# A change to a kernel

A Trainium2 kernel in raw Bass. Each change is traced through the code before it is run; then its result is given, and at the end why.

## The inputs

From the reference program:

~~~python
D_MODEL = 1024
BATCH = 1
SEQ = 1024
DEPTH = 1
GRID_W = 64
CTX_LEN = 256
HEAD_DIM = 64
A_HEADS = 4
A_KV_HEADS = 2
A_WIDTH = A_HEADS * HEAD_DIM
A_KV_WIDTH = A_KV_HEADS * HEAD_DIM
HY_WIDTH = 256
HY_ORDER = 2
HY_IN = (HY_ORDER + 1) * HY_WIDTH
HY_BANDS = 16
HY_EMB_DIM = 1 + 2 * HY_BANDS
HY_HIDDEN = 64
HY_FILTER_CH = 2 * HY_ORDER * HY_WIDTH
HY_FAST_DECAY = 0.3
HY_SLOW_DECAY = 1.5
HY_TARGET = 1e-2
D_HEADS = 4
D_VALUE_DIM = 2 * HEAD_DIM
D_WIDTH = D_HEADS * D_VALUE_DIM
D_QK_WIDTH = D_HEADS * 2 * HEAD_DIM
MIX_WIDTH = A_WIDTH + HY_WIDTH + D_WIDTH
IN_SPLITS = (A_WIDTH, A_WIDTH + A_KV_WIDTH, A_WIDTH + 2 * A_KV_WIDTH, A_WIDTH + 2 * A_KV_WIDTH + HY_IN, A_WIDTH + 2 * A_KV_WIDTH + HY_IN + D_QK_WIDTH, A_WIDTH + 2 * A_KV_WIDTH + HY_IN + 2 * D_QK_WIDTH)
IN_WIDTH = A_WIDTH + 2 * A_KV_WIDTH + HY_IN + 2 * D_QK_WIDTH + D_WIDTH
D_FF = 2816
ROPE_THETA = 10000.0
Q_BLOCK = 128
EPS = 1e-6
BLK = 128
NEG_INF = -1e30
SWA_WINDOW = 128
A_Q_HEADS = 4
def setup_inputs(seed=0):
    out = dict(first_inputs(seed))
    for name, value in second_inputs(seed + 1).items():
        if name != "x":
            out[name + "_2"] = value
    return out
def setup_inputs(seed=0):
    import zlib
    import numpy as np
    out = dict(_drawn_inputs(seed))
    spreads = {}
    factors = {'norm1_g': 7.293,
     'norm2_g': 5.349,
     'qn_a': 8.0,
     'kn_a': 8.0,
     'qn_d': 8.0,
     'kn_d': 8.0,
     'lam_q1': 8.0,
     'lam_k1': 8.0,
     'lam_q2': 8.0,
     'lam_k2': 8.0,
     'hy_conv_b': 3.788,
     'hy_fb3': 4.727,
     'hy_freq': 8.0,
     'g_out': 5.864,
     'ffn_conv_b': 8.0,
     'sinks_2': 64.0,
     'rel_bias_2': 7.745,
     'mla_q_norm_2': 8.0,
     'mla_kv_norm_2': 8.0,
     'b_route_group_2': 27.206,
     'b_route_expert_2': 21.636}
    for name, (base, spread) in spreads.items():
        noise = np.random.default_rng([zlib.crc32(name.encode()), seed]).standard_normal(out[name].shape)
        drawn = base * np.exp(spread * noise) if base else spread * noise
        out[name] = jnp.asarray(drawn.astype(out[name].dtype))
    for name, factor in factors.items():
        out[name] = (out[name] * factor).astype(out[name].dtype)
    return out
~~~

## The kernel

This version passes the check below. Parts that the changes do not touch are left out, as marked.

~~~python
import numpy as np
import concourse.bass as bass
from concourse import mybir
F32 = mybir.dt.float32
U32 = mybir.dt.uint32
ALU = mybir.AluOpType
ACT = mybir.ActivationFunctionType
AX = mybir.AxisListType
MUL, ADD, SUB, MAX = ALU.mult, ALU.add, ALU.subtract, ALU.max
T = 1024
EPS = 1e-6
MAGIC = 12582912.0
# ... lines 13 to 15 left out
PCOLS = [("g1n", 8), ("g2n", 8), ("bmod", 48), ("c", 16), ("hcw", 18), ("hcb", 6), ("fcw", 66), ("fcb", 22),
# ... lines 17 to 19 left out
CCOLS = [("ident", 128), ("ones", 128), ("o1024", 128), ("o256", 128), ("o128", 128), ("blk64", 128),
# ... lines 21 to 23 left out
    at, out = 0, {}
# ... lines 25 to 41 left out
M_S = M_P + NP_
# ... lines 43 to 46 left out
        self.nc, self.e, self.name, self.at = nc, e, name, at
# ... lines 48 to 50 left out
    def step(self, *events):
        self.n += 1
        self.newest = (self.sem, self.n)
        for event in events:
            self.at[event] = self.newest
        return self.sem, 1
    def last(self):
        return self.newest
    def wait_ge(self, sem, n):
        if self.passed.get(sem.name, 0) < n:
            self.passed[sem.name] = n
            self.e.wait_ge(sem, n)
class Turns:
    def __init__(self, nc, engine, name, n):
        self.engine, self.sems, self.counts, self.i = engine, [nc.alloc_semaphore(f"{name}{k}") for k in range(n)], [0] * n, 0
# ... lines 66 to 91 left out
def build(nc, X, out):
    arena = nc.alloc_sbuf_tensor("arena", [128, TOTAL], F32)
    psum = nc.alloc_psum_tensor("ps", [128, 8, 512], F32)
    vt, st, gt, dma = nc.vector, nc.scalar, nc.gpsimd, nc.sync
    at = {}
    V, A, G, P, S = (Engine(nc, e, n, at) for e, n in ((vt, "dve"), (st, "act"), (gt, "pool"), (nc.tensor, "pe"), (dma, "sp")))
    LD = Turns(nc, S, "sp_dma", 12)
    GD = Turns(nc, G, "gather", 16)
    def sb(off, n, p0=0, p1=128):
        assert off + n <= TOTAL
        return arena[p0:p1, off:off + n]
    def con(name, p0=0, p1=128):
        o, n = CO[name]
        return sb(M_C + o, n, p0, p1)
    def par(name, i=None, p0=0, p1=128):
        o, n = PO[name]
        return sb(M_P + o, n, p0, p1) if i is None else sb(M_P + o + i, 1, p0, p1)
# ... lines 109 to 111 left out
    def bk(b, n=512, p0=0, p1=128, off=0):
        return psum[p0:p1, b, off:off + n]
    mm, turn, ident = nc.tensor.matmul, nc.tensor.transpose, con("ident")
# ... lines 115 to 120 left out
    held, bank = {b: [] for b in range(8)}, {}
    def claim(*banks):
        for b in banks:
            for event in held[b]:
                P.wait_ge(*(yield event))
            held[b] = []
# ... lines 127 to 137 left out
    def wat(n):
        return M_WR + (n % NWR) * WSZ
    def wready(n):
        return wsem[n % NWR], 16 * (n // NWR + 1)
    def sp_weights(a, b):
        for n in range(a, b):
            name, i = plan[n]
            if n >= NWR:
                S.wait_ge(*(yield ("w", n - NWR)))
            dma.dma_start(out=sb(wat(n), X[name].shape[2], 0, X[name].shape[1]), in_=X[name][i]).then_inc(wsem[n % NWR], 16)
    BIG = M_BIG
    MOD = M_S
    AMUL = M_S + 96
    AMUL2 = M_S + 112
    HT = M_HT
    HC = BIG + 29120
    modv = sb(MOD, 96).rearrange("p (c k j) -> p c k j", c=6, j=2)
    sc = par("c").rearrange("p (k j) -> p k j", j=2)
    KF = BIG
    PM = BIG + 8192
    UF = BIG + 8192
    YF = BIG + 12288
    VX = BIG + 16384
    TMP = BIG + 22528
    FW3 = BIG + 31168
    BI, RN = FW3 + 1024, FW3 + 1536
    DEC = VX + 4096
    A1 = TMP + 2048
    A2 = A1 + 1024
    H1 = TMP + 5500
    SQ0, RS0 = VX, [VX + 1024, VX + 2560, VX + 1024]
    FAS = [BIG, BIG + 2048]
    kf = sb(KF, 8192).rearrange("p (d k o c) -> p d k o c", d=4, k=4, o=2)
    uf = sb(UF, 4096).rearrange("p (d k c) -> p d k c", d=4, k=4)
    yf = sb(YF, 4096).rearrange("p (d k c) -> p d k c", d=4, k=4)
# ... lines 173 to 186 stand in the diff
        P.wait_ge(*(yield ("cons",)))
        P.wait_ge(*(yield ("macc", i)))
        for c in range(2):
            ins = mm(bk(7, 1, off=c), sb(macc[i] + c * 128, 128), con("ones")[:, 0:1], True, True)
        ins.then_inc(*P.step(("modp", i)))
        held[7] = [("mod", i)]
    def dve_mod_first():
        b = par("bmod")[:, 0:16].rearrange("p (a u) -> p a u", u=1).broadcast_to([128, 16, 2])
        V.wait_ge(*(yield ("modp", 7)))
        vt.tensor_tensor(sb(MOD, 32).rearrange("p (a j) -> p a j", j=2), bk(6, 32).rearrange("p (a j) -> p a j", j=2), b, ADD).then_inc(*V.step(("mod", 7)))
    def dve_mod_bias(i):
        to = sb(MOD + 4 * i, 4).rearrange("p (a j) -> p a j", j=2)[:, :, 0]
        V.wait_ge(*(yield ("modp", i)))
        vt.tensor_tensor(to, bk(7, 2), par("bmod")[:, 2 * i:2 * i + 2], ADD).then_inc(*V.step(("mod", i)))
    def dve_mod_sums(i):
        V.wait_ge(*(yield ("silu",)))
        V.wait_ge(lmod, 16 * (i - 7))
        if i > 9:
            V.wait_ge(*(yield ("modp", i - 2)))
        a = sb(macc[i], 256)
        vt.tensor_scalar(a, sb(WM, 256), sc[:, 0, 0:1], None, MUL).then_inc(*V.step())
        for k in range(1, 8):
            vdone()
            vt.scalar_tensor_tensor(a, sb(WM + k * 256, 256), sc[:, k, 0:1], a, MUL, ADD).then_inc(*V.step(*([("macc", i)] if k == 7 else [])))
    def act_rsqrt(y, x, ready, done):
        A.wait_ge(*(yield ready))
        st.activation(y, x, ACT.Ln).then_inc(*A.step())
        adone()
        st.activation(y, y, ACT.Exp, scale=-0.5).then_inc(*A.step(done))
    def dve_newton(y, x, w):
        vt.scalar_tensor_tensor(w, x, -0.5, y, MUL, MUL).then_inc(*V.step())
        vdone()
        vt.tensor_tensor(w, w, y, MUL).then_inc(*V.step())
        vdone()
        vt.scalar_tensor_tensor(y, w, 1.5, y, ADD, MUL).then_inc(*V.step())
    norms0 = [(HT, 0, 512, 1024, 4), (HT, 512, 512, 1024, 4), (HC, 0, 256, 256, 1)]
    def pe_normalise(q):
        b, n = 4 + q % 2, norms0[q][2]
        yield from claim(b)
        P.wait_ge(*(yield ("cons",)))
        for k in range(8):
            P.wait_ge(*(yield ("square", q, k)))
            mm(bk(b, n), con("o1024"), sb(SQ0 + k % 2 * 512, n), k == 0, k == 7).then_inc(*P.step(("sumsq", q, k)))
        held[b] = [("nx", q)]
    def dve_mean_square(q):
        src, c0, n, width, parts = norms0[q]
        V.wait_ge(*(yield ("sumsq", q, 7)))
# ... lines 234 to 252 left out
    def pe_spectrum(tag, n, even, odd, width, late=None):
        P.wait_ge(*wready(n))
        wc = wat(n)
# ... lines 256 to 268 left out
    def act_spectrum(tag, prev, width, E0):
        for s in range(2):
# ... lines 271 to 273 left out
            st.activation(sb(E0 + s * 512, width), bk(2 * s + 1, width), ACT.Copy).then_inc(*A.step(("oddcopy",) + tag + (s,)))
# ... lines 275 to 279 left out
            vt.tensor_tensor(dst(2 * s), e, o, ADD).then_inc(*V.step())
            if s:
                vt.tensor_tensor(dst(3), o, e, SUB).then_inc(*V.step(("split",) + tag + (s,)))
            else:
                vt.tensor_tensor(dst(1), e, o, SUB).then_inc(*V.step(("split",) + tag + (s,)))
    def sp_front():
        LD.ready()
        dma.dma_start(out=sb(M_P, NP_), in_=X["params"]).then_inc(*LD.turn(("params",)))
        yield from sp_weights(0, 1)
        LD.ready()
        dma.dma_start(out=sb(M_C, NC_), in_=X["cons"]).then_inc(*LD.turn(("cons",)))
        yield from sp_weights(1, 2)
        for k in range(4):
            LD.ready()
            dma.dma_start(out=sb(HT + k * 2048, 2048), in_=X["xT"][:, k * 2048:(k + 1) * 2048]).then_inc(*LD.turn(("x", k)))
        LD.ready()
        dma.dma_start(out=sb(FW3, 1024), in_=X["fw3"]).then_inc(*LD.turn(("fw3",)))
        LD.ready()
        dma.dma_start(out=sb(HC, 2048), in_=X["cT"]).then_inc(*LD.turn(("cx",)))
        yield from sp_weights(2, 4)
        LD.ready()
        dma.dma_start(out=sb(DEC, 2048), in_=X["dec"][0]).then_inc(*LD.turn(("dec",)))
        LD.ready()
        dma.dma_start(out=sb(BI, 512), in_=X["hbias"]).then_inc(*LD.turn(("bi",)))
        yield from sp_weights(4, nth["win_a"][0])
    def pe_l1(j):
        P.wait_ge(*(yield ("abs", j)))
        for d in range(2):
            ins = mm(bk(7), con("ones"), sb(FAS[j % 2] + 1024 + d * 512, 512), j == 0 and d == 0, j == 7 and d == 1)
        ins.then_inc(*P.step(("l1", j)))
    def pe_front():
        n = nth["cz"][0]
        P.wait_ge(*(yield ("params",)))
        P.wait_ge(*wready(n))
        for h in range(2):
# ... lines 315 to 330 stand in the diff
        P.wait_ge(*(yield ("fw3",)))
        for j in range(8):
            b = 2 * (j % 2)
            yield from claim(b, b + 1)
            for d in range(2):
                ins = mm(bk(b + d), sb(H1 + j * 128, 128, 0, 65), sb(FW3 + d * 512, 512, 0, 65), True, True)
# ... lines 337 to 343 stand in the diff
        held[7] = [("rn",)]
    def pe_kf(kt):
        P.wait_ge(*(yield ("pm", 7)))
        yield from pe_spectrum((2, kt), nth["cf"][kt], lambda k, s: sb(PM + k * 1024 + s * 512, 512),
                               lambda k, s: sb(PM + (4 + k) * 1024 + s * 512, 512), 512)
    def act_kf(kt):
        yield from act_spectrum((2, kt), (2, kt - 1) if kt else None, 512, FW3)
    def dve_kf(kt):
        col = [kf[:, d, kt].rearrange("p o c -> p (o c)") for d in range(4)]
        yield from dve_spectrum((2, kt), 512, lambda d: col[d], FW3)
        vdone()
        for d in range(4):
            vt.tensor_tensor(col[d], col[d], sb(RN, 512), MUL).then_inc(*V.step())
        vdone()
        V.wait_ge(*(yield ("bi",)))
        for d in range(2):
            vt.tensor_tensor(col[d], col[d], sb(BI, 512), ADD).then_inc(*V.step(("kf", kt)))
    def dve_sine(f, b, brow, q):
        a, n = sb(A1, 1024, 0, 64), sb(A2, 1024, 0, 64)
        V.wait_ge(*(yield f))
        vt.tensor_scalar(a, psum[0:64, b:b + 2, :].rearrange("p a b -> p (a b)"), par(brow, 0, 0, 64), par("freq", 0, 0, 64),
                         ADD, MUL).then_inc(*V.step(("sine", q)))
        vdone()
        vt.tensor_scalar(n, a, float(1 / (2 * np.pi)), MAGIC, MUL, ADD).then_inc(*V.step())
        vdone()
        vt.tensor_scalar(n, n, -MAGIC, None, ADD).then_inc(*V.step())
        c1 = 6.28125
        c2 = float(np.float32(2 * np.pi - c1))
        c2 = float(np.float32(round(c2 * 2 ** 20) / 2 ** 20))
        c3 = 2 * np.pi - c1 - c2
        for cc in (c1, c2, c3):
            vdone()
            vt.scalar_tensor_tensor(a, n, -cc, a, MUL, ADD).then_inc(*V.step())
        vdone()
        vt.tensor_scalar(a, a, 3.1415925, -3.1415925, ALU.min, MAX).then_inc(*V.step(("arg", q)))
    def dve_front():
# ... lines 380 to 387 left out
        for j in range(8):
# ... lines 389 to 393 left out
            for d in range(2):
                vt.tensor_tensor(fv[:, d], bk(b + d).rearrange("p (o c) -> p o c", o=2),
                                 sb(DEC + j * 256, 256).rearrange("p (u c) -> p u c", u=1).broadcast_to([128, 2, 256]),
# ... lines 397 to 405 left out
            if j == 2:
                yield from dve_normalise(2)
            if j == 6:
                yield from dve_scales()
        for k in range(1, 8, 2):
            xx = sb(HT + k * 1024, 1024)
            vt.tensor_scalar(xx, xx, sb(AMUL + 2 * k, 1), modv[:, 0, k, 0:1], MUL, ADD).then_inc(*V.step(("h", 1)))
        V.wait_ge(*(yield ("l1", 7)))
        vt.tensor_scalar(sb(RN, 512), bk(7), EPS, None, ADD).then_inc(*V.step(("rn",)))
        vdone()
        vt.reciprocal(sb(RN, 512), sb(RN, 512)).then_inc(*V.step())
    def dve_scales():
        yield from dve_mod_first()
        am = sb(AMUL, 16).rearrange("p (k j) -> p k j", j=2)
        vdone()
        vt.tensor_scalar(am, modv[:, 1], 1.0, None, ADD).then_inc(*V.step())
        vdone()
        vt.tensor_tensor(am, am, par("g1n").rearrange("p (k u) -> p k u", u=1).broadcast_to([128, 8, 2]), MUL).then_inc(*V.step(("am",)))
        vdone()
        V.wait_ge(*(yield ("normed_pool", 1)))
    def dve_context():
        V.wait_ge(*(yield ("normed_pool", 2)))
        for k in range(8):
            xx = sb(HC + k * 256, 256)
            vt.tensor_scalar(xx, xx, sb(AMUL + 2 * k + 1, 1), modv[:, 0, k, 1:2], MUL, ADD).then_inc(*V.step(("hc",)))
    def act_squares(q, k0, k1):
        src, c0, n, width, parts = norms0[q]
        for k in range(k0, k1):
            A.wait_ge(*(yield ("x", k * parts // 8) if parts > 1 else ("cx",)))
            if q or k > 1:
                A.wait_ge(*(yield ("sumsq", q - (k < 2), (k - 2) % 8)))
            st.activation(sb(SQ0 + k % 2 * 512, n), sb(src + k * width + c0, n), ACT.Square).then_inc(*A.step(("square", q, k)))
    def act_front():
        A.wait_ge(*(yield ("params",)))
# ... lines 440 to 453 stand in the diff
            A.wait_ge(*(yield ("decay", j)))
# ... lines 455 to 460 stand in the diff
        A.wait_ge(*(yield ("normed", 1)))
        A.wait_ge(*(yield ("normed_pool", 1)))
        for k in range(0, 8, 2):
            xx = sb(HT + k * 1024, 1024)
            st.activation(xx, xx, ACT.Identity, bias=modv[:, 0, k, 0:1], scale=sb(AMUL + 2 * k, 1)).then_inc(*A.step(("h", 0)))
    def pool_front():
        for q in range(3):
            yield from pool_normalise(q)
    CVS = [TMP, TMP + 1026]
    CWS = [TMP + 2052, TMP + 3076]
    YH = TMP + 4096
    vx = sb(VX, 6144).rearrange("p (x j c) -> p x j c", x=3, j=8)
    ta = sb(TMP, 4096).rearrange("p (n k c) -> p n k c", n=4, k=4)
    yh = sb(YH, 2048).rearrange("p (j c) -> p j c", j=8)
    def hybank(f):
        return 6 - 2 * (f % 2)
    def pe_hy_turn(f):
        cw = sb(CWS[f % 2], 1024).rearrange("p (s e) -> p e s", e=2)
        P.wait_ge(*(yield ("conv3", f)))
        for e in range(2):
            b = hybank(f) + e
            yield from claim(b)
            for s in range(4):
                ins = turn(bk(b, 128, off=s * 128), cw[:, e, s * 128:(s + 1) * 128], ident)
            ins.then_inc(*P.step(("hyturn", f, e)))
            held[b] = [("hytok", f, e)]
    def act_hy_turn(f):
        for e in range(2):
            A.wait_ge(*(yield ("hyturn", f, e)))
            st.activation(vx[:, f // 2, 4 * e:4 * e + 4, (f % 2) * 128:(f % 2) * 128 + 128],
                          bk(hybank(f) + e).rearrange("p (a c) -> p a c", a=4), ACT.Copy).then_inc(*A.step(("hytok", f, e)))
    conv_in = [vx[:, 0], vx[:, 0]]
    conv_out = [vx[:, 0], yh]
    conv_x = [vx[:, 1], vx[:, 2]]
# ... lines 495 to 504 left out
    def pe_inverse(o, i):
# ... lines 506 to 509 left out
        for t in range(4):
# ... lines 511 to 513 left out
            for s in range(2):
                ins = mm(bk(b, 256), sb(wat(n) + t * 256 + s * 128, 128), yf[:, 2 * e + s, kt], kt == s == 0, kt == 3 and s == 1)
# ... lines 516 to 559 left out
    def pe_hy_proj(f):
# ... lines 561 to 565 left out
        for tc in range(2):
            for k in range(8):
                ins = mm(bk(b + tc), sb(wat(n) + k * 256 + f % 2 * 128, 128), sb(HT + k * 1024 + tc * 512, 512), k == 0, k == 7)
        ins.then_inc(*P.step(("hyproj", f), *([("w", n)] if f % 2 else [])))
        held[b] = held[b + 1] = [("hycopy", f)]
# ... lines 571 to 583 left out
    def act_hy_copy(f):
# ... lines 585 to 588 left out
        st.activation(sb(CVS[f % 2] + 1, 1024).rearrange("p (a b) -> p a b", a=2), psum[:, b:b + 2, :], ACT.Copy).then_inc(*A.step(("hycopy", f)))
# ... lines 590 to 605 left out
    def dve_conv3(f):
# ... lines 607 to 611 left out
        vt.tensor_scalar(to, sb(CV, 1024), par("hcw", f), par("hcb", f), MUL, ADD).then_inc(*V.step())
        vdone()
        vt.scalar_tensor_tensor(to, sb(CV + 1, 1024), par("hcw", 6 + f), to, MUL, ADD).then_inc(*V.step())
        vdone()
        vt.scalar_tensor_tensor(to, sb(CV + 2, 1024), par("hcw", 12 + f), to, MUL, ADD).then_inc(*V.step(("conv3", f)))
# ... lines 617 to 673 left out
    def pe_qkv():
        projb, sumb, rotb = ring([0, 1, 2, 3]), ring([4, 5]), ring([6])
        P.wait_ge(*(yield ("hc",)))
        for i in range(NJ + 3):
            if i < NJ:
# ... lines 679 to 682 left out
                for k in range(8):
                    if kind == "k":
                        x = sb(HC + k * 256, size) if c0 < 0 else sb(HT + k * 1024 + c0, size)
                        ins = mm(bk(b, size), sb(wat(n) + k * 256 + col, 128), x, k == 0, k == 7)
                    else:
                        x = sb(HC + k * 256 + g * 128, 128) if g < 2 else sb(HT + k * 1024 + (g - 2) * 128, 128)
                        ins = mm(bk(b, size), x, sb(wat(n) + k * 256 + col, size), k == 0, k == 7)
# ... lines 690 to 692 left out
            if is_qk(i - 1):
# ... lines 694 to 698 left out
                mm(bk(b, size), con("blk64"), sb(SC + t % 2 * 512, size), True, True).then_inc(*P.step(("qss", i - 1)))
                held[b] = [("qx", i - 1)]
            if is_rope(i - 3):
# ... lines 702 to 706 left out
                mm(bk(b, size), con("rot"), sb(SC + 3072 + t % 3 * 512, size), True, True).then_inc(*P.step(("qrot", i - 3)))
# ... lines 708 to 712 left out
        mm(bk(7, 2), con("ones", 0, 64), sb(M_S + 120, 2, 0, 64), True, True).then_inc(*P.step(("lamp",)))
        held[7] = [("lame",)]
    def act_qkv():
        A.wait_ge(*(yield ("convd", 1, 3, 1)))
        A.wait_ge(*(yield ("prod_pool", 1, 3)))
        for i in range(NJ + 1):
            if i < NJ:
# ... lines 720 to 722 left out
                if kind == "v":
                    st.activation(sb(dst, size), bk(b, size), ACT.Copy).then_inc(*A.step(("qv", i)))
# ... lines 725 to 734 left out
    def dve_qkv():
        vdone()
        vt.tensor_tensor(sb(M_S + 120, 2, 0, 64), par("lam", None, 0, 64)[:, 0:2], par("lam", None, 0, 64)[:, 2:4], MUL).then_inc(*V.step(("lamq",)))
        V.wait_ge(*(yield ("rope",)))
        V.wait_ge(*(yield ("prod_pool", 1, 3)))
        for i in range(NJ + 3):
            if is_qk(i - 1):
# ... lines 742 to 750 left out
                vt.scalar_tensor_tensor(to, bk(bank[("proj", i - 1)], size), par(g, 0), y, MUL, MUL).then_inc(*V.step(("qn", i - 1)))
# ... lines 752 to 768 left out
        vt.tensor_tensor(sb(AMUL2, 8), sb(AMUL2, 8), par("g2n"), MUL).then_inc(*V.step(("am2",)))
# ... lines 770 to 782 left out
    PTS = [BIG + 31168, BIG + 31168 + 1280, wat(nth["wout"][2]), wat(nth["wout"][3])]
# ... lines 784 to 819 left out
    def pe_turn(i, j, ttb):
        P.wait_ge(*(yield ("exp", i, 1) if units[i][0] == "a" else ("comb", i)))
        for g in range(3):
            b = next(ttb)
            yield from claim(b)
            for k in range(4 * g, min(10, 4 * g + 4)):
                ins = turn(bk(b, 128, off=k % 4 * 128), prob(i, j)[:, k * 128:k * 128 + 128], ident)
# ... lines 827 to 843 left out
        held[b] = [("yt4", i) if kind == "a" else ("y", i)]
    def pe_back(i, ttb):
# ... lines 846 to 849 left out
        turn(bk(b, 128), sb(YA, 128), ident).then_inc(*P.step(("back", i)))
        held[b] = [("y", i)]
    def pe_features(qt, ttb):
        y = YTK + qt % 2 * 1024
        P.wait_ge(*(yield ("yn", qt)))
        for h2 in range(2):
            b = next(ttb)
            yield from claim(b)
            for k in range(4):
                ins = turn(bk(b, 128, off=k * 128), sb(y + (4 * h2 + k) * 128, 128), ident)
# ... lines 860 to 880 left out
    def act_turn(i, j):
        x = side_of[i, j]
        for g in range(3):
# ... lines 884 to 887 left out
            st.activation(probt(i, j, g * 512, n), bk(bank[("turn", i, j, g)], n), ACT.Copy).then_inc(*A.step(("pt", i, j, g)))
    def act_yt4(i):
# ... lines 890 to 894 left out
        st.activation(sb(YA, 128), bk(bank[("val", i)], 128), ACT.Copy).then_inc(*A.step(("yt4", i)))
# ... lines 896 to 900 left out
    def act_norm(qt, k):
# ... lines 902 to 909 left out
        if k == 5:
            for h2 in range(2):
                A.wait_ge(*(yield ("feat", qt, h2)))
                b = bank[("feat", qt, h2)]
                for k in range(4):
# ... lines 915 to 918 left out
                    st.activation(to, bk(b, 128, off=k * 128), ACT.Copy, scale=par("gout", f)).then_inc(*A.step(("yt", qt, h2)))
# ... lines 920 to 1003 left out
    def pe_column_sum(tile, ready, done, tc, f):
# ... lines 1005 to 1007 left out
        mm(bk(6 + tc), con("o1024"), tile, f == 0, f == 7).then_inc(*P.step(done))
# ... lines 1009 to 1012 left out
    def pe_wout():
        banks = ring(range(6))
        P.wait_ge(*(yield ("yt", 7, 1)))
        for tc, f in halves:
# ... lines 1017 to 1020 left out
            for k in range(8):
                ins = mm(bk(b), sb(wat(n) + k * 256 + f % 2 * 128, 128), sb(YT + k * 1024 + tc * 512, 512), k == 0, k == 7)
# ... lines 1023 to 1061 left out
    def pe_glu():
        gate, lin = ring([0, 1, 2, 3]), ring([4, 5, 6, 7])
        for f in range(22):
            n = nth["wup"][f]
            for which, banks, done in ((0, gate, "gcopy"), (1, lin, "glu")):
                b = next(banks)
                next(banks)
                for tc in range(2):
# ... lines 1070 to 1072 left out
                    for k in range(8):
                        ins = mm(bk(b + tc), sb(wat(n) + k * 256 + which * 128, 128), sb(HT + k * 1024 + tc * 512, 512), k == 0, k == 7)
# ... lines 1075 to 1077 left out
    def act_glu():
        A.wait_ge(*(yield ("gluedge",)))
        for f in range(22):
# ... lines 1081 to 1085 left out
            st.activation(sb(CV + 1, 1024).rearrange("p (a b) -> p a b", a=2), psum[:, b:b + 2, :], ACT.Copy).then_inc(*A.step(("gcopy", f)))
            A.wait_ge(*(yield ("gconv", f)))
            st.activation(gg, gg, ACT.Gelu_apprx_tanh).then_inc(*A.step(("gelu", f)))
    def dve_glu():
# ... lines 1090 to 1092 left out
        for f in range(22):
            gg = sb(GB + f * 1024, 1024)
            V.wait_ge(*(yield ("gcopy", f)))
            vt.tensor_scalar(gg, sb(CV, 1024), par("fcw", f), par("fcb", f), MUL, ADD).then_inc(*V.step())
            vdone()
            vt.scalar_tensor_tensor(gg, sb(CV + 1, 1024), par("fcw", 22 + f), gg, MUL, ADD).then_inc(*V.step())
            vdone()
            vt.scalar_tensor_tensor(gg, sb(CV + 2, 1024), par("fcw", 44 + f), gg, MUL, ADD).then_inc(*V.step(("gconv", f)))
# ... lines 1101 to 1105 left out
    def pe_down():
        P.wait_ge(*(yield ("glu", 21)))
        banks = ring(range(8))
        for d in range(8):
            bs = [next(banks), next(banks)]
            for hh in range(2):
                n = nth["wdn"][2 * d + hh]
                P.wait_ge(*wready(n))
                for tc in range(2):
                    if hh == 0:
                        yield from claim(bs[tc])
                    for k in range(11):
                        ins = mm(bk(bs[tc]), sb(wat(n) + k * 128, 128), sb(GB + (11 * hh + k) * 1024 + tc * 512, 512),
# ... lines 1119 to 1142 left out
    tiles = [(ty, j) for ty in range(4) for j in range(8)]
    def view1(off, j, n=1, p0=0, p1=128):
        return sb(off + j * 128, 128 * n, p0, p1)
    def view4(off, j, n=1, p0=0, p1=128):
        return sb(off, 1024, p0, p1).rearrange("p (l d) -> p d l", d=4)[:, j // 2, j % 2 * 128:(j % 2 + n) * 128]
    def view8(off, j, n=1, p0=0, p1=128):
# ... lines 1149 to 1201 left out
    def pe_bproj(ty, i, banks):
# ... lines 1203 to 1208 left out
        for k in range(8):
            w, x = wat(n) + k * 256 + col, XT + k * 1024
# ... lines 1211 to 1216 left out
        held[b] = [("bin", ty, i)]
    def act_bproj(ty, i):
        n, kind, col, size, tile, dst = steps_of(ty)[i]
        if i % 2:
            A.wait_ge(*(yield ("bproj", ty, i)))
            st.activation(sb(dst, size), bk(bank[("bproj", ty, i)], size), ACT.Copy).then_inc(*A.step(("bin", ty, i)))
# ... lines 1223 to 1227 left out
    def pe_flip(ty):
        for c in range(2):
# ... lines 1230 to 1232 left out
            ins = mm(bk(6 + c), con("flip"), sb(AR[ty % 2] + 6144 + c * 512, 512), True, True)
        ins.then_inc(*P.step(("flip", ty)))
        held[6] = held[7] = [("flipped", ty)]
# ... lines 1236 to 1240 left out
        one = first(ty, j)
# ... lines 1242 to 1254 left out
        held[bs[0]] = held[bs[1]] = [("biased", ty, j)]
    def pe_bturn(ty, j):
        x, one = (8 * ty + j) % 3, first(ty, j)
        nk, c0 = (1, 128) if one else (2, 0)
        P.wait_ge(*(yield ("bsoft", ty, j)))
        for g in range(nk):
            yield from claim(4)
            for q in range(4):
                h, kb = divmod(4 * g + q, nk)
                ins = turn(bk(4, 128, off=q * 128), sb(SS + x * 1024 + h * 256 + c0 + kb * 128, 128), ident)
# ... lines 1265 to 1277 left out
        held[5] = [("bvals", ty, j)]
    def pe_band():
        side, sbk = ring([6, 7]), ring([0, 1, 2, 3])
        P.wait_ge(*(yield ("onehot",)))
        for ty in range(4):
            yield from claim(ty)
            mm(bk(ty, 384, 0, 4), par("relb", None, 0, 33)[:, 4 * ty:4 * ty + 4], sb(AR[1] + ty * 384, 384, 0, 33), True, True).then_inc(*P.step(("bline", ty)))
# ... lines 1285 to 1302 left out
        one = first(ty, j)
# ... lines 1304 to 1310 left out
    def act_bturn(ty, j):
# ... lines 1312 to 1318 left out
        st.activation(sb(PB, 512), bk(4), ACT.Copy).then_inc(*A.step(("pb", ty, j, 0)))
    def act_band():
        for ty in range(4):
            A.wait_ge(*(yield ("bline", ty)))
            st.activation(sb(LN + ty * 384, 384, 0, 4), bk(ty, 384, 0, 4), ACT.Copy).then_inc(*A.step(("line", ty)))
# ... lines 1324 to 1333 left out
    def dve_bsoft(ty, j):
        i, area, one = 8 * ty + j, AR[ty % 2], first(ty, j)
# ... lines 1336 to 1343 left out
        ps = psum[:, b:b + 2, :].rearrange("p a (h k) -> p (a h) k", h=2)[:, :, c0:256]
        vt.scalar_tensor_tensor(s, ps, 0.125, bias, MUL, ADD).then_inc(*V.step(("biased", ty, j)))
        vdone()
        st = BST + i % 4 * 24
        if ty == 0:
# ... lines 1349 to 1351 left out
            vt.tensor_tensor(mx, mx, par("sink"), MAX).then_inc(*V.step())
# ... lines 1353 to 1357 left out
    def dve_bturn(ty, j):
        if ty == 0:
            s = BST + (8 * ty + j) % 4 * 24
            V.wait_ge(*(yield ("bsoft", ty, j)))
            vt.tensor_tensor(sb(s + 12, 4), par("sink"), sb(s + 4, 4), ADD).then_inc(*V.step(("bsink", j)))
# ... lines 1363 to 1369 left out
    def dve_bvals(ty, j):
        i, s = 8 * ty + j, BST + (8 * ty + j) % 4 * 24
        V.wait_ge(*(yield ("bval", ty, j)))
        if ty == 0:
            rb = sb(s + 8, 4).rearrange("p (h u) -> p h u", u=1).broadcast_to([128, 4, 64])
# ... lines 1375 to 1431 left out
    def dve_merge():
# ... lines 1433 to 1457 left out
        for g in range(3):
            vt.tensor_tensor(ew[g], ew[g], dn, MUL).then_inc(*V.step())
            vdone()
            vt.tensor_tensor(ogv[g][:, :, 0:64], ogv[g][:, :, 0:64], ew[g].broadcast_to([128, 32, 64]), MUL).then_inc(*V.step())
# ... lines 1462 to 1467 left out
    def pe_rope(event, off, tc, banks, ready):
# ... lines 1469 to 1471 left out
        bank[event] = b
        mm(bk(b, 512, 64, 96), con("rotm", 64, 96), sb(off + tc * 512, 512, 64, 96), True, True).then_inc(*P.step(event))
        held[b] = [event + ("read",)]
# ... lines 1475 to 1483 left out
    def pe_lowrank(banks):
        w2c = nth["w2c"]
        for i, (c, col, dst) in enumerate(lowrank):
            for tc in range(2):
# ... lines 1488 to 1490 left out
                for k in range(8):
                    ins = mm(bk(b), sb(wat(w2c[c]) + k * 256 + col, 128), sb(XT + k * 1024 + tc * 512, 512), k == 0, k == 7)
# ... lines 1493 to 1495 left out
        for tc in range(2):
            b = next(banks)
            yield from claim(b)
            for k in range(8):
                ins = mm(bk(b, 512, 64, 96), sb(wat(w2c[1]) + k * 256 + 128, 32), sb(XT + k * 1024 + tc * 512, 512), k == 0, k == 7)
# ... lines 1501 to 1503 left out
        for i, tiles, gain, ones, sq, r in rms:
# ... lines 1505 to 1507 left out
            for tc in range(2):
                for t in range(len(tiles)):
                    ins = mm(bk(bs[tc]), con(ones), sb(sq + t * 1024 + tc * 512, 512), t == 0, t == len(tiles) - 1)
# ... lines 1511 to 1518 left out
        for j in range(8):
# ... lines 1520 to 1522 left out
            mm(bk(b), sb(CKV + j * 128, 128), sb(wat(n) + 512, 512), True, True).then_inc(*P.step(("mv", j)))
            held[b] = [("mvc", j)]
    def act_lowrank():
        A.wait_ge(*(yield ("obx",)))
        st.activation(sb(AR[1] + 32, 96), sb(AR[1] + 32, 96), ACT.Exp).then_inc(*A.step(("obe",)))
        for i, (c, col, dst) in enumerate(lowrank):
            for tc in range(2):
                A.wait_ge(*(yield ("low", i, tc)))
                st.activation(sb(dst + tc * 512, 512), bk(bank[("low", i, tc)]), ACT.Copy).then_inc(*A.step(("lowc", i, tc)))
        for tc in range(2):
            A.wait_ge(*(yield ("kr", tc)))
            st.activation(sb(KR + tc * 512, 512, 64, 96), bk(bank[("kr", tc)], 512, 64, 96), ACT.Copy).then_inc(*A.step(("krc", tc)))
        A.wait_ge(*(yield ("ob",)))
        adone()
        for i, tiles, gain, ones, sq, r in rms:
            for t, off in enumerate(tiles):
                st.activation(sb(sq + t * 1024, 1024), sb(off, 1024), ACT.Square).then_inc(*A.step(("msq", i)))
        for i, tiles, gain, ones, sq, r in rms:
            yield from act_rsqrt(sb(r, 1024), sb(r + 1024, 1024), ("mx", i), ("me", i))
        for j in range(1, 8, 2):
            A.wait_ge(*(yield ("mv", j)))
            st.activation(sb(VH + j * 512, 512), bk(bank[("mv", j)]), ACT.Copy).then_inc(*A.step(("mvc", j)))
    def dve_lowrank():
        for i, tiles, gain, ones, sq, r in rms:
# ... lines 1547 to 1549 left out
        for i, tiles, gain, ones, sq, r in rms:
# ... lines 1551 to 1553 left out
            for t, off in enumerate(tiles):
                vt.scalar_tensor_tensor(sb(off, 1024), sb(off, 1024), par(gain, t), sb(r, 1024), MUL, MUL).then_inc(*V.step(("mn",)))
# ... lines 1556 to 1560 left out
    def pe_heads(hh, banks):
        wq, wk = nth["wuq"][0], nth["wukv"][0]
        P.wait_ge(*wready(wq))
        for h4 in range(4):
            h = 4 * hh + h4
            last = h == 7
            for tc in range(2):
                b = next(banks)
                yield from claim(b)
                for k in range(2):
                    ins = mm(bk(b, 512, 0, 96), sb(wat(wq) + k * 768 + h * 96, 96), sb(CQ + k * 1024 + tc * 512, 512), k == 0, k == 1)
# ... lines 1572 to 1578 left out
                mm(bk(b, 512, 0, 64), sb(wat(wk) + h * 64, 64), sb(CKV + tc * 512, 512), True, True).then_inc(*P.step(("mk", h, tc), *([("w", wk)] if last and tc else [])))
                held[b] = [("mkc", h, tc)]
    def act_heads(hh):
# ... lines 1582 to 1585 left out
        for h4 in range(4):
            h = 4 * hh + h4
            for tc in range(2):
                A.wait_ge(*(yield ("mq", h, tc)))
                st.activation(sb(QH + h4 * 1024 + tc * 512, 512, 0, 96), bk(bank[("mq", h, tc)], 512, 0, 96), ACT.Copy).then_inc(*A.step(("mqc", h, tc)))
            st.activation(sb(KH + h4 * 1024, 1024, 64, 96), sb(KR, 1024, 64, 96), ACT.Copy).then_inc(*A.step(("mkr", h)))
# ... lines 1592 to 1620 left out
        held[b] = [("mo", m)]
    def pe_mturn(m, banks):
        hh, qt, h4 = mla[m]
        P.wait_ge(*(yield ("mexp", m)))
        for g in range(1 + qt // 4):
            b = next(banks)
            yield from claim(b)
            for k in range(4 * g, min(qt + 1, 4 * g + 4)):
                ins = turn(bk(b, 128, off=k % 4 * 128), sb(PP + m % 3 * 1024 + k * 128, 128), ident)
# ... lines 1630 to 1647 left out
    def act_mturn(m):
# ... lines 1649 to 1652 left out
        st.activation(sb(PT2 + m % 2 * 1024, n), bk(bank[("mturn", m, 0)], n), ACT.Copy).then_inc(*A.step(("mpt", m, 0)))
# ... lines 1654 to 1686 left out
    def dve_mmax(m):
# ... lines 1688 to 1691 left out
        vt.tensor_tensor(x[:, nkey - 128:nkey], x[:, nkey - 128:nkey], con("caus"), ADD).then_inc(*V.step())
# ... lines 1693 to 1712 left out
    def pe_tofeat(banks):
        P.wait_ge(*(yield ("mo", NM - 1)))
        for j in range(8):
            for h2 in range(2):
                b = next(banks)
                yield from claim(b)
                for k in range(4):
                    ins = turn(bk(b, 128, off=k * 128), sb(OT + j * 1024 + (4 * h2 + k) * 128, 128), ident)
# ... lines 1721 to 1726 left out
    def act_tofeat():
        for j in range(8):
            A.wait_ge(*(yield ("of", j, 1)))
            st.activation(*ofeat(j, 1), ACT.Copy).then_inc(*A.step(("ofc", j, 1)))
# ... lines 1731 to 1734 left out
    def pe_mean(tc, f):
# ... lines 1736 to 1738 left out
        mm(bk(6 + tc), con("o1024"), sb(XT + f * 1024 + tc * 512, 512), f == 0, f == 7).then_inc(*P.step(("mu", tc, f)))
        if f == 7:
            held[6 + tc] = [("cent", tc, 7)]
    def pe_variance(tc, k):
# ... lines 1743 to 1745 left out
        mm(bk(6 + tc), con("o1024"), sb(SQ2 + k % 4 * 512, 512), k == 0, k == 7).then_inc(*P.step(("lnv", tc, k)))
        if k == 7:
            held[6 + tc] = [("lnx", tc)]
    def pe_wout2():
# ... lines 1750 to 1753 left out
        for tc in range(2):
            for f in range(8):
# ... lines 1756 to 1759 left out
                for k in range(8):
                    ins = mm(bk(b), sb(wat(n) + k * 256 + f % 2 * 128, 128), sb(OF + k * 1024 + tc * 512, 512), k == 0, k == 7)
# ... lines 1762 to 1777 left out
    def act_lnscale(tc):
        r = R2 + tc * 1536
        yield from act_rsqrt(sb(r, 512), sb(r + 512, 512), ("lnx", tc), ("lne", tc))
        for k in range(8):
            xx = sb(XT + k * 1024 + tc * 512, 512)
            A.wait_ge(*(yield ("lnh", tc, k)))
            st.activation(xx, xx, ACT.Identity, bias=par("l1b", k)).then_inc(*A.step(("ln", tc)))
# ... lines 1785 to 1796 left out
    def dve_lnscale(tc):
# ... lines 1798 to 1803 left out
        for k in range(8):
            xx = sb(XT + k * 1024 + tc * 512, 512)
            vt.scalar_tensor_tensor(xx, xx, par("l1g", k), sb(r, 512), MUL, MUL).then_inc(*V.step(("lnh", tc, k)))
# ... lines 1807 to 1830 left out
    def wide(name, n):
        return con(name).rearrange("p (u e) -> p u e", u=1).broadcast_to([128, 8, n])
# ... lines 1833 to 1846 left out
    def pe_tokens(j, banks):
        P.wait_ge(*(yield ("ln", j // 4)))
        for h2 in range(2):
            b = next(banks)
            yield from claim(b)
            for k in range(4):
                ins = turn(bk(b, 128, off=k * 128), sb(XT + (4 * h2 + k) * 1024 + j * 128, 128), ident)
# ... lines 1854 to 1856 left out
    def act_tokens(j):
        for h2 in range(2):
            A.wait_ge(*(yield ("xt", j, h2)))
            st.activation(sb(XK + j * 1024 + h2 * 512, 512), bk(bank[("xt", j, h2)]), ACT.Copy).then_inc(*A.step(("xk", j, h2)))
# ... lines 1861 to 1865 left out
    def pe_route():
# ... lines 1867 to 1869 left out
        for tc in range(2):
# ... lines 1871 to 1873 left out
            for k in range(8):
                ins = mm(bk(b, 512, 0, 36), sb(wat(n) + k * 36, 36), sb(XT + k * 1024 + tc * 512, 512), k == 0, k == 7)
# ... lines 1876 to 1884 left out
        for j in range(8):
            ins = turn(bk(b, 36, off=36 * j), sb(LT + j * 128, 128, 0, 36), con("ident", 0, 36)[:, 0:36])
        bank["lgt"] = b
        ins.then_inc(*P.step(("lgt",)))
        held[b] = [("lg",)]
# ... lines 1890 to 1894 left out
        mm(bk(b, 288), con("ones"), cum, True, False)
        bank["rank"] = b
        mm(bk(b, 256), con("ltri"), msum.rearrange("p j e -> p (j e)"), False, True).then_inc(*P.step(("cumrank",)))
        held[b] = [("rank",)]
# ... lines 1899 to 1906 left out
        held[b] = [("slots",)]
# ... lines 1908 to 1916 left out
    def dve_pick(v, ri, n, one, tmp):
# ... lines 1918 to 1921 left out
        vt.tensor_tensor(e, v, m.broadcast_to([128, 8, n]), ALU.is_equal).then_inc(*V.step())
# ... lines 1923 to 1927 left out
        vt.tensor_tensor(one, e, m2.broadcast_to([128, 8, n]), ALU.is_equal).then_inc(*V.step())
    def groupwise(a):
        return a.rearrange("p j (g u) -> p (j g) u", u=1).broadcast_to([128, 32, 8])
# ... lines 1931 to 1936 left out
    def dve_choose():
# ... lines 1938 to 1940 left out
        rb = par("rtb").rearrange("p (u e) -> p u e", u=1).broadcast_to([128, 8, 36])
# ... lines 1942 to 1945 left out
        vt.tensor_tensor(ge, lg[:, :, 0:4], gm.broadcast_to([128, 8, 4]), SUB).then_inc(*V.step(("gex",)))
# ... lines 1947 to 1975 left out
    def dve_place():
        V.wait_ge(*(yield ("cumrank",)))
        b = bank["rank"]
        vt.tensor_scalar(nb, bk(b, 32, off=256), 1 / 128, 63.5 / 128, MUL, ADD).then_inc(*V.step())
# ... lines 1980 to 1988 left out
        vt.tensor_tensor(rank, bk(b, 256).rearrange("p (j e) -> p j e", j=8),
                         strt.rearrange("p (u e) -> p u e", u=1).broadcast_to([128, 8, 32]), ADD).then_inc(*V.step(("rank",)))
        vt.tensor_tensor(cv, incl.rearrange("p (u e) -> p u e", u=1).broadcast_to([128, NBLK, 32]),
                         con("bidx").rearrange("p (b u) -> p b u", u=1).broadcast_to([128, NBLK, 32]), ALU.is_le).then_inc(*V.step())
# ... lines 1993 to 1997 left out
        vt.tensor_scalar(be, be, con("pidx"), None, ADD).then_inc(*V.step())
        vdone()
        vt.tensor_copy(widx.bitcast(U32), be).then_inc(*V.step(("widx",)))
        for q, oh in enumerate((oh1, oh2)):
# ... lines 2002 to 2010 left out
            vt.tensor_tensor(slot_a[q], wide("iota", 128), pm.broadcast_to([128, 8, 128]), ALU.is_equal).then_inc(*V.step())
            vt.tensor_tensor(slot_b[q], wide("bidx", NBLK), fb.broadcast_to([128, 8, NBLK]), ALU.is_equal).then_inc(*V.step())
            vdone()
            vt.tensor_tensor(slot_b[q], slot_b[q], con("tok").rearrange("p (j u) -> p j u", u=1).broadcast_to([128, 8, NBLK]),
# ... lines 2015 to 2058 left out
    def pe_ex(i):
        for h2 in range(2):
            yield from claim(h2)
            P.wait_ge(*(yield ("xg", i)))
            for k in range(4):
                ins = turn(bk(h2, 128, off=k * 128), sb(XG + i % 2 * 1024 + (4 * h2 + k) * 128, 128), ident)
# ... lines 2065 to 2075 left out
        held[b] = [("eh", i)]
    def pe_edn(i):
# ... lines 2078 to 2080 left out
        for k in range(2):
            ins = turn(bk(b, 128, off=k * 128), sb(HB + i % 2 * 256 + k * 128, 128), ident)
        ins.then_inc(*P.step(("eht", i)))
        held[b] = [("ehc", i)]
# ... lines 2085 to 2100 left out
    def act_experts():
        for i in range(NBLK + 2):
            if i < NBLK:
# ... lines 2104 to 2106 left out
                st.activation(sb(XB + i % 2 * 1024 + 512, 512), bk(1), ACT.Copy).then_inc(*A.step(("xb", i, 1)))
# ... lines 2108 to 2112 left out
            if i >= 2:
# ... lines 2114 to 2116 left out
                st.activation(sb(YB + i % 2 * 1024 + 512, 512), bk(7), ACT.Copy).then_inc(*A.step(("eyc", i - 2, 1)))
# ... lines 2118 to 2316 left out
def _constants():
# ... lines 2318 to 2324 left out
    put("ident", np.eye(128))
# ... lines 2326 to 2389 left out
    return dict(cons=c, zf=zf, dec=dec.astype(f), cf=cf.reshape(4, 128, 2048).astype(f), ci=ci.reshape(8, 128, 1024).astype(f),
                rope=rope, rope2=r2, onehot=oh.reshape(33, 1536))
def _layout(I):
    I = {k: np.asarray(v) for k, v in I.items()}
    K = _constants()
# ... lines 2395 to 2404 left out
    put("g1n", feat(I["norm1_g"][0])); put("g2n", feat(I["norm2_g"][0])); put("bmod", feat(I["b_mod"][0]))
# ... lines 2406 to 2433 left out
    D = dict(
        cons=K["cons"], params=prm, cz=K["zf"][None], fw3=fw3, dec=K["dec"], cf=K["cf"], ci=K["ci"], rope=K["rope"], rope2=K["rope2"],
# ... lines 2436 to 2470 left out
~~~

## The check

Each version is built for the chip and then run in the instruction-level simulator with its race detector on. The run must end, and the outputs must be finite and agree with the reference within bounds. A version can fail by a data race, a semaphore race, a deadlock, NaN or inf, wrong values, a read of memory that it has not written, or a refusal by the build. The simulator fills memory that was never written with NaN and refuses most reads of bytes that still belong to an earlier tile.

## Change 1, to the kernel above

~~~diff
--- before.py
+++ after.py
@@ -173,14 +173,30 @@
     macc = {i: M_S + 188 + 256 * (i % 2) for i in range(8, 24)}
     WM = BIG + 31168
     lmod = nc.alloc_semaphore("late_mod")
-    def pe_mod_direct(i):
+    MROW = TMP
+    def pe_mod_row(i):
         n = nth["wmod"][i]
         P.wait_ge(*(yield ("silu",)))
         P.wait_ge(*wready(n))
-        for c in range(2):
-            for k in range(8):
-                ins = mm(bk(6, 2, off=4 * i + 2 * c), sb(wat(n) + k * 256 + c * 128, 128), sc[:, k, :], k == 0, k == 7)
-        ins.then_inc(*P.step(("modp", i), ("w", n)))
+        q = 32 * (i % 2)
+        if i > 1:
+            P.wait_ge(*(yield ("modc", i - 2)))
+        for k in range(8):
+            ins = mm(bk(6, 256, q, q + 2), sc[:, k, :], sb(wat(n) + k * 256, 256), k == 0, k == 7)
+        ins.then_inc(*P.step(("modr", i), ("w", n)))
+    def act_mod_row(i):
+        A.wait_ge(*(yield ("modr", i)))
+        q = 32 * (i % 2)
+        st.activation(sb(MROW + i // 2 * 256, 256, q, q + 2), bk(6, 256, q, q + 2), ACT.Copy).then_inc(*A.step(("modc", i)))
+    def pe_mod_columns():
+        P.wait_ge(*(yield ("cons",)))
+        for i in (6, 7):
+            P.wait_ge(*(yield ("modc", i)))
+        for i in range(8):
+            q = 32 * (i % 2)
+            for c in range(2):
+                ins = mm(bk(6, 2, off=4 * i + 2 * c), sb(MROW + i // 2 * 256 + c * 128, 128, q, q + 2), con("ident", q, q + 2)[:, q:q + 2], True, True)
+        ins.then_inc(*P.step(("modp", 7)))
         held[6] = [("mod", 7)]
     def pe_mod_sum(i):
         yield from claim(7)
@@ -315,16 +331,16 @@
             ins = mm(bk(h, 512, 0, 64), par("fw1", None, 0, 33), sb(wat(n) + h * 512, 512, 0, 33), True, True)
         ins.then_inc(*P.step(("f1",), ("w", n)))
         held[0] = held[1] = [("sine", 1)]
-        yield from pe_mod_direct(0)
+        yield from pe_mod_row(0)
         P.wait_ge(*(yield ("h1",)))
         for h in range(2):
             ins = mm(bk(h + 2, 512, 0, 64), par("fw2", None, 0, 64), sb(H1 + h * 512, 512, 0, 64), True, True)
         ins.then_inc(*P.step(("f2",)))
         held[2] = held[3] = [("sine", 2)]
         yield from pe_normalise(0)
-        yield from pe_mod_direct(1)
+        yield from pe_mod_row(1)
         yield from pe_normalise(1)
-        yield from pe_mod_direct(2)
+        yield from pe_mod_row(2)
         yield from pe_normalise(2)
         P.wait_ge(*(yield ("h2",)))
         P.wait_ge(*(yield ("ones",)))
@@ -337,7 +353,9 @@
             ins.then_inc(*P.step(("filt", j)))
             held[b] = held[b + 1] = [("decay", j)]
             if j < 5:
-                yield from pe_mod_direct(3 + j)
+                yield from pe_mod_row(3 + j)
+            if j == 6:
+                yield from pe_mod_columns()
             if j:
                 yield from pe_l1(j - 1)
         yield from pe_l1(7)
@@ -440,14 +458,17 @@
         st.activation(par("c"), par("c"), ACT.Silu).then_inc(*A.step(("silu",)))
         A.wait_ge(*(yield ("arg", 1)))
         st.activation(sb(H1, 1024, 0, 64), sb(A1, 1024, 0, 64), ACT.Sin).then_inc(*A.step(("h1",)))
+        yield from act_mod_row(0)
         yield from act_squares(0, 0, 8)
         yield from act_squares(1, 0, 2)
         yield from act_rsqrt(sb(RS0[0], 512), sb(RS0[0] + 512, 512), ("nx", 0), ("ne", 0))
+        yield from act_mod_row(1)
         yield from act_squares(1, 2, 8)
         A.wait_ge(*(yield ("arg", 2)))
         st.activation(sb(H1, 1024, 0, 64), sb(A1, 1024, 0, 64), ACT.Sin).then_inc(*A.step(("h2",)))
         yield from act_squares(2, 0, 2)
         yield from act_rsqrt(sb(RS0[1], 512), sb(RS0[1] + 512, 512), ("nx", 1), ("ne", 1))
+        yield from act_mod_row(2)
         yield from act_squares(2, 2, 8)
         for j in range(8):
             FA = FAS[j % 2]
@@ -455,6 +476,8 @@
             if j > 1:
                 A.wait_ge(*(yield ("l1", j - 2)))
             st.activation(sb(FA + 1024, 1024), sb(FA, 1024), ACT.Abs).then_inc(*A.step(("abs", j)))
+            if j < 5:
+                yield from act_mod_row(3 + j)
             if j == 1:
                 yield from act_rsqrt(sb(RS0[2], 256), sb(RS0[2] + 512, 256), ("nx", 2), ("ne", 2))
         A.wait_ge(*(yield ("am",)))
~~~

### Trace

1. The diff, hunk by hunk.
- Hunk 1: adds `MROW = TMP`. Replaces `pe_mod_direct` by `pe_mod_row` (PSUM bank 6, partitions q..q+2, columns 0..256, event `modr`), `act_mod_row` (copy of bank 6 to `MROW`, event `modc`) and `pe_mod_columns` (16 matmuls into bank 6, columns 0..32, event `("modp", 7)`, `held[6]`).
- Hunk 2: `pe_front` calls `pe_mod_row(0..2)` in the old places.
- Hunk 3: `pe_mod_row(3 + j)` for j < 5; `pe_mod_columns()` at j == 6.
- Hunk 4: `act_mod_row(0..2)` placed in `act_front`.
- Hunk 5: `act_mod_row(3 + j)` after each Abs for j < 5.

2. Arithmetic. `mm(bk(6,256,q,q+2), sc[:, k, :], w_k)` has lhsT [128,2] and rhs [128,256], giving row[j, col] on partitions q..q+1, 256 columns, within one bank. The column matmul has lhsT [2,128] at partition q and rhs `ident[q:q+2, q:q+2]`, a 2×2 identity, giving out[128,2] = row.T at offset 4i+2c. That is the layout `pe_mod_direct` wrote, and `dve_mod_first` reads `bk(6, 32)` as before. lhsT and rhs both start at q, which is 0 or 32, a legal row tile position. The values agree.

3. Where MROW lies. i//2 runs 0..3, so MROW covers TMP..TMP+1024 floats, partitions 0..1 and 32..33. `A1 = TMP + 2048`, `A2 = TMP + 3072`, `H1 = TMP + 5500`, `DEC = VX + 4096` = BIG+20480..22528 ends exactly at TMP = BIG+22528. `FAS` is BIG..BIG+4096, `RS0` ends below VX+3584. No printed front-phase buffer overlaps. Each piece read by `pe_mod_columns` is written by `act_mod_row(i)`: i=0 partitions 0..1 offset 0, i=3 partitions 32..33 offset 256, i=7 partitions 32..33 offset 768. The waits on `modc` 6 and 7 are counts on the ACT semaphore past all earlier copies. Later reuse: `CVS[0] = TMP` is written by `act_hy_copy` after `hyproj`, a PE event later than `pe_mod_columns` in matmul order; other writers of CVS are in lines left out. Nothing unwritten is read.

4. Rows in bank 6 against the copies. Even i uses quadrant 0, odd i quadrant 1. Row i=2 writes partitions 0..1 after `P.wait_ge(("modc", 0))`; row i=7 writes 32..33 after `modc` 5. While ACT reads row i, PE can write row i+1 in the other quadrant. The Trainium skill, "PSUM — Partial Sum Buffer", states that engines on different quadrants of one bank run clean, and that a `first_mm` clears bits only over the quadrants written. Each row's group begins with `k == 0` as its start flag. The columns overwrite the rows only after `modc` 6 and 7, when ACT has finished with both quadrants. These orders hold.

5. Is there a cycle among the waits? `pe_mod_row(2)` waits `modc` 0, which ACT issues right after `h1`, needing `modr` 0, issued before PE waits for `h1`. ACT `act_mod_row(1)` follows `act_squares(1,0,2)`, needing `sumsq (0,6),(0,7)`; PE does `pe_normalise(0)` then row 1, so `modr` 1 arrives. `act_mod_row(2)` comes after `act_squares(2,0,2)`, which needs `sumsq (1,·)`; PE issues row 2 before `pe_normalise(2)`, fine. In the loop, PE at j: filt j, row 3+j (needs `modc` 1+j), l1(j−1). For j=2, `modc` 3 is issued by ACT at its j=0, after `abs` 0, needing `decay` 0 and `filt` 0. ACT at j=4 needs `l1` 2 (PE j=3) and `modr` 7 (PE j=4). All point backwards.

6. The moved event `("modp", 7)`. It now fires at PE j == 6, after `filt` 6. DVE calls `dve_scales` at its j == 6, after `decay` 6, and waits for `modp` 7. PE at j=6 needs `modc` 7 (ACT j=4) and, earlier, the claim on `decay` 4. It does not need anything DVE issues after `dve_scales`. PE j=7 claims `decay` 5, already issued. `held[6]` is set at the end as before. The `("w", n)` release is kept on each row; the `modp` events 0..6 vanish, and `dve_mod_sums` uses `("modp", i-2)` only for i > 9, so 8 and up. No deadlock follows from the printed lines.

7. The column matmuls among themselves. For i=0 the operands start at partition 0 with K=2, row tile (0,0). For i=1 they start at partition 32, row tile (32,0). Both write bank 6 over all 128 partitions, at columns 0..4 and 4..8. The 16 matmuls are issued back to back, with only `ins.then_inc(*P.step(("modp", 7)))` on the last and no wait between them. The row tile changes seven times: i=0→1, 1→2, up to 6→7. Can two different row tiles write one bank × quadrant unsynchronised? The Trainium skill, "TensorE: Matmul & The Clock Gate", states that matmuls in distinct row groups run concurrently, starting a few nanoseconds apart. The Trainium skill, "PSUM — Partial Sum Buffer", states that different row tiles must not access one bank at once, that software must synchronise them, and that at 1–2 columns per matmul the measured result is silently wrong sums. Here each writes 2 columns, and disjoint columns do not help. No line orders matmul (i=0, c=1) against (i=1, c=0). This is a PSUM bank conflict, present on every schedule, since the instructions are adjacent in the PE stream.

8. Do the start flags harm the columns? Every column matmul has `True, True`, so each overwrites its own columns and only clears bits elsewhere; data stays. No accumulation is lost.

9. Operand legality. `sc[:, k, :]` as fp32 stationary with M=2 and output at partition 32 sets column tile 32, allowed. ACT reads PSUM and writes SBUF at start partition 0 or 32 in fp32. No refusal is visible in the printed code.

10. Weighing. Values, buffers and waits close in steps 2–6, 8 and 9. The fault left is step 7: row tiles 0 and 32 write bank 6 with nothing between them, met at PE j == 6 on every run. The quadrant sharing of step 4 would, if treated by whole bank, be the same kind of fault and met earlier. The forecast is a data race, a PSUM bank conflict in bank 6; a pass remains possible if PE queue order is taken as sufficient.

Verdict before the run: it fails with a data race (chance of passing: 35 in 100).

### Result

The version failed with a data race.

~~~text
PsumBankConflict: PSUM bank conflict (core 0): PE WRITE(ps) and the earlier PE WRITE(ps) both use PSUM bank 6, partitions 0-31, and nothing orders them: the earlier instruction is PE instruction #118 and engine PE is only synchronized with PE instructions through #108. PSUM collision: two Tensor Engine matmuls from different row tiles (stationary operands at SBUF partitions 0 and 32, tiling mode 32x128) write the same PSUM bank quadrant (partitions 0-127 and 0-127) without ordering. The PE array runs different row tiles of one tiling mode concurrently; on trn2 this is NRT error 1004 (PSUM_COLLISION) at 4 or more fp32 columns per matmul and silently wrong sums at 1-2 columns.
Prior Instruction I-473 :  PE Matmult out=[dt.float32@ps_set+3074:[[4096, 128], [1, 2]]] in=[dt.float32@arena_set+16384:[[53200, 2], [1, 2]], dt.float32@arena_set+41686:[[53200, 2], [1, 128]]] start_tensor_calc=True stop_tensor_calc=True tile_size=(32, 128) tile_position=(0, 0) 
Current Instruction I-474 :  PE Matmult out=[dt.float32@ps_set+3076:[[4096, 128], [1, 2]]] in=[dt.float32@arena_set+1718816:[[53200, 2], [1, 2]], dt.float32@arena_set+1743958:[[53200, 2], [1, 128]]] start_tensor_calc=True stop_tensor_calc=True tile_size=(32, 128) tile_position=(32, 0) 
~~~

## Trying a fix

Step 7 of the trace found this fault. Prior I-473 at ps offset 3074 is i=0, c=1 on row tile (0, 0); current I-474 at 3076 is i=1, c=0 on (32, 0). Both write bank 6, and PE is synchronised only through #108, short of #118.

~~~diff
--- before.py
+++ after.py
@@ -193,6 +193,9 @@
         for i in (6, 7):
             P.wait_ge(*(yield ("modc", i)))
-        for i in range(8):
+        for i in (0, 2, 4, 6, 1, 3, 5, 7):
             q = 32 * (i % 2)
+            if i == 1:
+                ins.then_inc(*P.step())
+                P.wait_ge(*P.last())
             for c in range(2):
                 ins = mm(bk(6, 2, off=4 * i + 2 * c), sb(MROW + i // 2 * 256 + c * 128, 128, q, q + 2), con("ident", q, q + 2)[:, q:q + 2], True, True)
~~~

The eight matmuls of row tile 0 now finish before the eight of row tile 32 start, so the row tile changes once, across a completed semaphore wait. Offsets still follow i, and the last matmul still raises modp 7. The extra increment goes through P.step(), so later counts stay consistent, and the wait is on an already issued matmul, so it cannot deadlock. The remaining risk is a left-out early write to TMP, such as a zero at the edge of CVS[0], which MROW would meet. Chance of passing: 82 in 100.

The patched version passed the check.

The run confirms that one completed wait between the row tiles satisfies the check; the patched version was not run on a chip. It cures the fault and keeps the rows, copies and transposes. It gives up the overlap of row tiles 0 and 32 inside the column pass. Keeping all the rows, in bank 6 and in `MROW`, on partitions 0..1 would also leave one row tile, at the cost of a wider `MROW` and of each row waiting for the copy of the row before it; this was not run. The forecast's early write to TMP was a guess at left-out lines, and the run showed no fault there.

## Why change 1 failed

The rule, stated alike by the message and the Trainium skill, "PSUM — Partial Sum Buffer": matmuls from different row tiles of one tiling mode must not write one bank × quadrant without synchronisation.

The replaced `pe_mod_direct` also packed bank 6, but its operands always spanned partitions 0–127, one row tile.

On a chip the values would likely be wrong: the skill page reports silently wrong sums at 1–2 columns per matmul, and these write 2 (not run on a chip).

The trace in hindsight. Step 7 decided it and named the reported pair.

The result settles step 10's doubts: PE queue order does not suffice across row tiles, and the quadrant sharing of step 4 drew no objection in the simulator; the patched version keeps it unchanged.

Some steps rested on left-out lines. Step 3's bound for `RS0`, VX+3584, counts only the printed `act_rsqrt` operands, not the scratch of `dve_newton`, and its reuse of `CVS` leans on unseen waits. Step 6 placed `dve_scales` "after `decay` 6" without the line that steps `decay`.

To carry over. When a change adds small-K matmuls whose operands start at different partitions (0 and 32 here), list each one's row tile and output bank. Two row tiles of one tiling mode must not write one bank × quadrant unordered, even at disjoint columns: separate banks, or a semaphore wait or an explicit drain between them, cure it.
